# A change to a kernel

A Trainium2 kernel in raw Bass. Each change is traced through the code before it is run; then its result is given, and at the end why.

## The inputs

From the reference program:

~~~python
D_MODEL = 1024
BATCH = 1
SEQ = 256
DEPTH = 2
DEC_BATCH = 1
DEC_SEQ = 32
PAST_LEN = 256
CHUNK = 64
D_RNN = D_MODEL
RNN_BLOCKS = 16
RNN_BW = D_RNN // RNN_BLOCKS
CONV_W = 4
RG_C = 8.0
HEAD_DIM = 64
N_Q_HEADS = D_MODEL // HEAD_DIM
N_KV_HEADS = 2
GQA = N_Q_HEADS // N_KV_HEADS
WINDOW = 128
WIN_CHUNKS = WINDOW // CHUNK
ROPE_THETA = 10000.0
N_EXPERTS = 64
TOP_K = 8
N_GROUPS = 8
TOPK_GROUPS = 4
D_EXPERT = 256
D_SHARED = 256
ROUTED_SCALE = 2.5
MOE_BLOCK = 128
DN_ALPHA = (2 * DEPTH) ** 0.25
DN_BETA = (8 * DEPTH) ** -0.25
LN_EPS = 1e-5
Q_OFF = D_RNN
K_OFF = Q_OFF + N_Q_HEADS * HEAD_DIM
V_OFF = K_OFF + N_KV_HEADS * HEAD_DIM
GR_OFF = V_OFF + N_KV_HEADS * HEAD_DIM
GA_OFF = GR_OFF + D_MODEL
IN_COLS = GA_OFF + D_MODEL
kernel_name = 'hawk_swa_moe_streaming_step'
~~~

The reference program's inputs, by name, type and shape:

~~~text
x_prompt: float32 [1, 256, 1024]
x_sample: float32 [1, 32, 1024]
cache_k: float32 [2, 1, 128, 2, 64]
cache_v: float32 [2, 1, 128, 2, 64]
state_h: float32 [2, 1, 1024]
state_conv: float32 [2, 1, 3, 1024]
w_in: float32 [2, 1024, 4352]
conv_w: float32 [2, 4, 1024]
conv_b: float32 [2, 1024]
w_a: float32 [2, 16, 64, 64]
b_a: float32 [2, 1024]
w_x: float32 [2, 16, 64, 64]
b_x: float32 [2, 1024]
a_param: float32 [2, 1024]
sinks: float32 [2, 16]
w_br_rnn: float32 [2, 1024, 1024]
w_br_attn: float32 [2, 1024, 1024]
w_out: float32 [2, 1024, 1024]
ln1_g: float32 [2, 1024]
ln1_b: float32 [2, 1024]
w_router: float32 [2, 1024, 64]
e_bias: float32 [2, 64]
w1: float32 [2, 64, 1024, 256]
w3: float32 [2, 64, 1024, 256]
w2: float32 [2, 64, 256, 1024]
ws1: float32 [2, 1024, 256]
ws3: float32 [2, 1024, 256]
ws2: float32 [2, 256, 1024]
ln2_g: float32 [2, 1024]
ln2_b: float32 [2, 1024]
~~~

## The kernel

This version passes the check below. Parts that the changes do not touch are left out, as marked.

~~~python
from contextlib import ExitStack
import concourse.bass as bass
from concourse import mybir
F32 = mybir.dt.float32
F32R = mybir.dt.float32r
I32 = mybir.dt.int32
ALU = mybir.AluOpType
ACT = mybir.ActivationFunctionType
AX_X = mybir.AxisListType.X
P = 128
D = 1024
KC = D // P
TP, TS = 256, 32
T = TP + TS
TOK = [(0, 128), (128, 128), (256, 32)]
NT = len(TOK)
HD = 64
NQ = D // HD
NKV = 2
CONV_W = 4
RG_C = 8.0
NE, TOPK, NG, TOPG = 64, 8, 8, 4
EPG = NE // NG
DE = 256
ME = DE // P
ROUTED_SCALE = 2.5
SCALE = HD ** -0.5
WIN = 128
PAST = 256
CHUNK = 64
LN_EPS = 1e-5
Q_OFF, K_OFF = D, 2 * D
V_OFF = K_OFF + NKV * HD
GR_OFF = V_OFF + NKV * HD
GA_OFF = GR_OFF + D
CAP = 64
SWAP = (0, 1, 5, 6)
QUAD = 4
NQUAD = NE // QUAD
MAX_ROUNDS = -(-T // CAP)
XC = (CONV_W - 1) + TP + (CONV_W - 1) + TS
US = TP + (CONV_W - 1)
U = US + TS
V_CW, V_CB, V_BA, V_BX, V_AP, V_G1, V_B1, V_G2, V_B2, V_H0, V_CS = 0, 4, 5, 6, 7, 8, 9, 10, 11, 12, 13
NV = 16
CONSTS = dict(ident=P, upper=P, ones=P, mask=3 * P, cos=T, sin=T, iota=QUAD * CAP, pads=4, thr=MAX_ROUNDS - 1, valid=NT, blank=NT)
C_AT, _n = {}, 0
for _k, _w in CONSTS.items():
    C_AT[_k] = _n
    _n += _w
NCONST = _n
BIG = 1.0e30
MARK = -3.0e38
Z_RNN, Z_Q, Z_K, Z_V, Z_LRU, Z_GATE, Z_OUT, Z_FILL1, Z_SH2, Z_FILL2, Z_N = 0, 8, 16, 17, 18, 34, 50, 58, 66, 74, 82
Z_HALF = Z_N // 2
Z_FIRST = KC // 2
PIECES = ([("in", 256 * j) for j in range(4)] + [("q", j) for j in range(4)] + [("in", K_OFF)]
# ... lines 58 to 60 left out
ND = len(PIECES)
D_IN, D_Q, D_KV, D_G, D_BR, D_OUT, D_ROUTER = 0, 4, 8, 9, 17, 25, 29
RING = 3
DMAS = {"q": 4, "br_attn": 2}
SLOT_INC = [sum(16 * DMAS.get(PIECES[d][0], 1) for d in range(s, ND, RING)) for s in range(RING)]
VECTOR_DMAS, CACHED_DMAS = 11, 6
EXPERTS_AFTER = (D_G, D_G + 2, D_G + 4, D_BR, D_BR + 2, D_BR + 4)
GATES_AHEAD = ((0, 1), (2, 3), (4,))
GATES_WITH = ((5, 6), (7,), (8,), (9, 10), (11,), (12, 13), (14,), (15,))
H_WITH = 2
FREE = 1
def piece_landed(L, d):
    return L * SLOT_INC[d % RING] + sum(16 * DMAS.get(PIECES[x][0], 1) for x in range(d % RING, d + 1, RING))
def z_count(L, i):
    return Z_FIRST + L * Z_HALF + i // 2
def build(nc, inp, out, depth, alpha):
    with ExitStack() as ctx:
        def sb(name, shape, dt=F32, scope=ctx):
            return scope.enter_context(nc.sbuf_tensor(name, shape, dt))
        def sem(name):
            return ctx.enter_context(nc.semaphore(name))
        ps = ctx.enter_context(nc.psum_tensor("ps", [P, 8, 512], F32))
        cst = sb("cst", [P, NCONST])
        C = {k: cst[:, C_AT[k]:C_AT[k] + w] for k, w in CONSTS.items()}
# ... lines 85 to 89 left out
        gperm_all = sb("gperm_all", [P, depth, 2, KC])
        ebias_all = sb("ebias_all", [P, depth, NE])
        sink_all = sb("sink_all", [P, depth, NQ])
        kcT_all = sb("kcT_all", [P, depth, WIN])
# ... lines 94 to 98 left out
        mv = sb("mv", [P, NT, 2])
        gate = sb("gate", [P, NT, NE])
        rank = sb("rank", [P, NT, NE])
        rounds = sb("rounds", [P, 2], I32)
        small = sb("small", [P, 4, depth, KC])
# ... lines 104 to 112 left out
        S = sb("S", [P, 2, 2, 3 * P], scope=s1)
# ... lines 114 to 151 left out
        sel = sb("sel", [P, NT, NE], scope=s2b)
        score = sb("score", [P, NT, NE], scope=s2b)
        tr = sb("tr", [P, NT, 8], scope=s2b)
        rs = sb("rs", [P, 8], scope=s2b)
        hs = sb("hs", [P, ME, T], scope=s2b)
# ... lines 157 to 181 left out
        own = sem("dve_own")
# ... lines 183 to 230 left out
        sh_ready = sem("sh_ready")
        sh_silu = sem("sh_silu")
        sh_hid = sem("sh_hid")
# ... lines 234 to 252 left out
        def wait_piece_used(eng, L, d):
# ... lines 254 to 270 left out
            else:
                eng.wait_ge(sh_ready, L * 2 + (1 if kind == "s1" else 2))
                return
            eng.wait_ge(z_ready[i % 2], z_count(L, i) + 1)
        def carry_wait(eng):
            eng.sem_inc(wait_carried[eng.engine], 1)
# ... lines 277 to 312 left out
            def load_w13(L, i, es):
                for e in es:
                    at = L * NE + i * QUAD + e
                    for j, w in enumerate(("w1", "w3")):
                        src = inp[w].rearrange("l e (p k) c -> (l e) p (k c)", k=KC)[bass.ds(at, 1)]
                        sp.dma_start(experts[:, e, j, :], src.rearrange("o p x -> p (o x)")).then_inc(w13_in[e], 16)
            def load_w2(L, i, u):
                for e in (2 * u, 2 * u + 1):
                    at = L * NE + i * QUAD + e
                    src = inp["w2"].rearrange("l e (m p) c -> (l e) p m c", p=P)[bass.ds(at, 1)]
                    dst = experts[:, e, 2, :].rearrange("p (m c) -> p m c", m=ME)
                    sp.dma_start(dst, src.rearrange("o p m c -> p (o m) c")).then_inc(w2_in[e], 16)
# ... lines 325 to 393 left out
        def _(pe):
            mm, transpose = nc.tensor.matmul, nc.tensor.transpose
            def bank_of(L, i):
                pe.wait_ge(z_free[i % 2], z_count(L, i))
                return ps[:, i % 2, :]
            def over_features(bank, d, col, rhs, n):
                w = dense[:, d % RING, :].rearrange("p (k c) -> p k c", k=KC)
                for k in range(KC):
                    last = mm(bank[:, 0:n], w[:, k, col:col + P], rhs(k), start=k == 0, stop=k == KC - 1)
                return last
            def piece(L, d):
                pe.wait_ge(dense_in[d % RING], piece_landed(L, d))
            def fill_xT(wait):
                for c in range(KC):
                    wait(c)
                    for t, (at, n) in enumerate(TOK):
                        last = transpose(ps[:, c % 2, at:at + n], tok[0:n, t, c * P:c * P + P], ident[0:n, 0:n])
                    last.then_inc(z_ready[c % 2], 1)
            def to_tokens(src):
                for t, (at, n) in enumerate(TOK):
                    for h in range(2):
                        for c in range(4):
                            last = transpose(ps[0:n, 2 + 2 * t + h, c * P:c * P + P], src[:, 4 * h + c, at:at + n], ident)
                        last.then_inc(tok_ps, 1)
# ... lines 418 to 420 left out
            pe.wait_ge(x_in, 32)
            fill_xT(lambda c: pe.wait_ge(z_free[c % 2], c // 2) if c >= 2 else None)
            pe.wait_ge(vectors_in, VECTOR_DMAS * 16)
            pe.wait_ge(cached_in, CACHED_DMAS * 16)
# ... lines 425 to 432 left out
            for L in range(depth):
# ... lines 434 to 436 left out
                for m in range(KC):
                    if m % 2 == 0:
                        piece(L, D_IN + m // 2)
                    over_features(bank_of(L, Z_RNN + m), D_IN + m // 2, m % 2 * P, xk, T).then_inc(z_ready[m % 2], 1)
                for c in range(KC):
                    if c % 2 == 0:
                        piece(L, D_Q + c // 2)
                    over_features(bank_of(L, Z_Q + c), D_Q + c // 2, c % 2 * P, xk, T).then_inc(z_ready[c % 2], 1)
                piece(L, D_KV)
                over_features(bank_of(L, Z_K), D_KV, 0, xk, T).then_inc(z_ready[Z_K % 2], 1)
                bank = bank_of(L, Z_V)
                w = dense[:, D_KV % RING, :].rearrange("p (k c) -> p k c", k=KC)
# ... lines 449 to 453 left out
                for c in range(KC):
                    pe.wait_ge(u_ready, L * KC + c + 1)
                    for j in range(2):
                        bank = bank_of(L, Z_LRU + 2 * c + j)
                        mm(bank[:, 0:U], wax[:, j, c, :], u_[:, c, :], start=True, stop=True).then_inc(z_ready[j], 1)
                def gate_chunks(ms):
                    for m in ms:
                        if m % 2 == 0:
                            piece(L, D_G + m // 2)
                        over_features(bank_of(L, Z_GATE + m), D_G + m // 2, m % 2 * P, xk, T).then_inc(z_ready[m % 2], 1)
                def pair_scores(c):
                    if c == 0:
                        pe.wait_ge(s_exp, L * (KC + 1) + 1)
                    else:
                        pe.wait_ge(s_masked, L * KC + c)
                    for h in range(2):
                        lo, hi = h * HD, h * HD + HD
                        mm(ps[:, 2 + h, 0:TP], qT[lo:hi, c, P:TP], kT[lo:hi, 0:TP], start=True, stop=True)
                        last = mm(ps[:, 2 + h, TP:TP + P], qT[lo:hi, c, 0:P], kT[lo:hi, 0:P], start=True, stop=True)
                    last.then_inc(s_scores, 1)
                pe.wait_ge(q_ready, L * (KC + 1) + KC + 1)
                transpose(ps[:, 7, 0:P], kT[:, TP - WIN:TP], ident)
                transpose(ps[0:TS, 7, P:2 * P], kT[:, TP:T], ident).then_inc(out_rows, 1)
                for h in range(2):
                    lo, hi = h * HD, h * HD + HD
                    for a in range(2):
                        for i in range(4):
                            q = qT[lo:hi, 4 * a + i, TP:T]
                            o = ps[32 * i:32 * i + 32, 2 + h, a * 160:a * 160 + 160]
                            mm(o[:, 0:WIN], q, kcT_all[lo:hi, L, :], start=True, stop=True)
                            last = mm(o[:, WIN:WIN + TS], q, kT[lo:hi, TP:T], start=True, stop=True)
                last.then_inc(s_scores, 1)
                gate_chunks(GATES_AHEAD[0])
# ... lines 487 to 497 left out
                for h in range(2):
# ... lines 499 to 501 left out
                    for a in range(2):
                        o = ps[lo:hi, 6, a * P:a * P + P]
                        mm(o, vc_all[:, L, lo:hi], pt[:, a * P:a * P + P], start=True, stop=False)
                        last = mm(o, v[0:TS, 2, lo:hi], ptn[0:TS, a * P:a * P + P], start=False, stop=True)
                last.then_inc(s_o, 1)
                gate_chunks(GATES_AHEAD[2])
                def pair_output(c):
                    n = L * (KC + 1) + c + 1
                    pe.wait_ge(s_pT_kept, n + 1)
                    pe.wait_ge(o_ready, n)
                    for h in range(2):
                        lo, hi = h * HD, h * HD + HD
                        pt = PTa[:, c % 2, h, :]
                        mm(ps[lo:hi, 6, P:2 * P], v[:, 0, lo:hi], pt[:, 0:P], start=True, stop=False)
                        mm(ps[lo:hi, 6, P:2 * P], v[:, 1, lo:hi], pt[:, P:2 * P], start=False, stop=True)
                        last = mm(ps[lo:hi, 6, 0:P], v[:, 0, lo:hi], pt[:, 2 * P:3 * P], start=True, stop=True)
                    last.then_inc(s_o, 1)
                for c in range(KC):
# ... lines 520 to 540 left out
                for j in range(KC // 2):
                    for i, (src, sig) in enumerate(((hT, br_rnn_ready), (qT, br_ready))):
                        if j == 0 and i == 1:
                            pe.wait_ge(o_ready, (L + 1) * (KC + 1))
                        piece(L, D_BR + 2 * j + i)
                        for m in (2 * j, 2 * j + 1):
                            if m >= 2 and i == 0:
                                pe.wait_ge(br_used, L * KC + m - 1)
                            over_features(ps[:, 2 + 2 * i + m % 2, :], D_BR + 2 * j + i, m % 2 * P,
                                          lambda k: src[:, k, :], T).then_inc(sig, 1)
                pe.wait_ge(br_used, (L + 1) * KC)
                for m in range(KC):
                    if m % 2 == 0:
                        piece(L, D_OUT + m // 2)
                    over_features(bank_of(L, Z_OUT + m), D_OUT + m // 2, m % 2 * P, lambda k: mT[:, k, :], T)\
                        .then_inc(z_ready[m % 2], 1)
                for b in range(2):
                    pe.wait_ge(z_free[b], z_count(L, Z_OUT + KC))
                pe.wait_ge(out_kept, 2 * L + 2)
                to_tokens(yP)
                pe.wait_ge(tok_act, (2 * L + 1) * NT)
                pe.wait_ge(tok_dve, 2 * L + 1)
                fill_xT(lambda c: bank_of(L, Z_FILL1 + c))
                piece(L, D_ROUTER)
                for b in range(2):
                    pe.wait_ge(z_free[b], z_count(L, Z_FILL1 + KC))
                w = dense[:, D_ROUTER % RING, 0:KC * NE].rearrange("p (k c) -> p k c", k=KC)
                for t, (at, n) in enumerate(TOK):
                    for k in range(KC):
                        last = mm(ps[0:n, 2, t * NE:t * NE + NE], xT[:, k, at:at + n], w[:, k, :], start=k == 0, stop=k == KC - 1)
                last.then_inc(logits, 1)
                def shared_up(j):
                    piece(L, D_ROUTER + 1 + j)
                    for m in range(ME):
                        last = over_features(ps[:, 4 + 2 * j + m, :], D_ROUTER + 1 + j, m * P, xk, T)
                    last.then_inc(sh_ready, 1)
                shared_up(0)
                pe.wait_ge(sel_ready, L + 1)
                for t in range(NT):
                    o = ps[:, 3, t * NE:t * NE + NE]
                    for x in range(t):
                        mm(o, C["ones"], sel[:, x, :], start=x == 0, stop=False)
                    mm(o, C["upper"], sel[:, t, :], start=t == 0, stop=True)
                for t in range(NT):
                    last = mm(ps[:, 3, NT * NE:(NT + 1) * NE], C["ones"], sel[:, t, :], start=t == 0, stop=t == NT - 1)
                last.then_inc(ranks, 1)
                shared_up(1)
                def shared_down():
                    d = D_ROUTER + 3
                    piece(L, d)
                    pe.wait_ge(sh_hid, (L + 1) * 2)
                    w = dense[:, d % RING, :].rearrange("p (m c) -> p m c", m=ME)
                    for c in range(KC):
                        bank = bank_of(L, Z_SH2 + c)
                        for m in range(ME):
                            last = mm(bank[:, 0:T], w[:, m, c * P:c * P + P], hs[:, m, :], start=m == 0, stop=m == ME - 1)
                        last.then_inc(z_ready[c % 2], 1)
                    for b in range(2):
                        pe.wait_ge(z_free[b], z_count(L, Z_SH2 + KC))
                def gather(n, added, js=range(4)):
                    pe.wait_ge(oh_ready, n + 1)
                    pe.wait_ge(c_added, FREE + added * KC)
                    for j in js:
                        for k in (2 * j, 2 * j + 1):
                            o = ps[:, SWAP[j], k % 2 * 256:k % 2 * 256 + 256]
                            x = slice(k * P, k * P + P)
                            if k == 0:
                                pe.wait_ge(xh_ready, (L + 1) * NT)
                                pe.wait_ge(xl_ready, (L + 1) * NT)
                            if k == 4:
                                pe.wait_ge(sh_hid, (L + 1) * ME)
                            for t in range(NT - 1):
                                mm(o, xh[:, t, x], oh[:, t, :], start=t == 0, stop=False)
                                mm(o, xl[:, t, x], oh[:, t, :], start=False, stop=False)
                            last = mm(o, xh[:, NT - 1, x], oh[:, NT - 1, :], start=False, stop=True)
                        last.then_inc(xg_full, 1)
                def up(n, u):
                    pe.wait_ge(xg_kept, n * 4 + 4)
                    pe.wait_ge(hidT_ready, FREE + n * 2 + u)
                    for e in (2 * u, 2 * u + 1):
                        pe.wait_ge(w13_in[e], (n + 1) * 32)
                    for k in range(KC):
                        for e in (2 * u, 2 * u + 1):
                            last = mm(ps[e % 2 * CAP:(e % 2 + 1) * CAP, 2, :], xg[:, k, e * CAP:e * CAP + CAP],
                                      experts[:, e, 0:2, k * DE:k * DE + DE], start=k == 0, stop=k == KC - 1)
                    last.then_inc(w13_done, 1)
                def turn(n, u):
                    pe.wait_ge(hid_ready, FREE + n * 2 + u + 1)
                    for m in range(ME):
                        last = transpose(ps[:, 2, m * P:m * P + P], hid[:, m * P:m * P + P], ident)
                    last.then_inc(hid_turned, 1)
                def down(n, u):
                    pe.wait_ge(hidT_ready, FREE + n * 2 + u + 1)
                    pe.wait_ge(yl_ready, FREE + (n * 2 + u) * 2)
                    for e in (2 * u, 2 * u + 1):
                        pe.wait_ge(w2_in[e], (n + 1) * 16)
                    for b in range(2):
                        for m in range(ME):
                            for e in (2 * u, 2 * u + 1):
                                last = mm(ps[e % 2 * CAP:(e % 2 + 1) * CAP, 3 + b, :], hidT[:, m, e % 2 * CAP:(e % 2 + 1) * CAP],
                                          experts[:, e, 2, m * D + b * 512:m * D + b * 512 + 512], start=m == 0, stop=m == ME - 1)
                        last.then_inc(w2_done, 1)
                def slots_to_tokens(n, u):
                    pe.wait_ge(og_ready, n + 1)
                    pe.wait_ge(ohT_ready, FREE + n * 2 + u)
                    for t in range(NT):
                        last = transpose(ps[:, 7, t * P:t * P + P], og[:, t, u * P:u * P + P], ident)
                    last.then_inc(ohT_full, 1)
                def combine(n, cs=range(KC)):
                    pe.wait_ge(ohT_ready, FREE + n * 2 + 2)
                    pe.wait_ge(yl_ready, FREE + n * 4 + 4)
                    for c in cs:
                        if c >= len(SWAP):
                            pe.wait_ge(c_added, FREE + n * KC + c - len(SWAP) + 1)
                        o = ps[:, SWAP[c % len(SWAP)], 0:T]
                        for u in range(2):
                            mm(o, yh[:, u, c * P:c * P + P], ohT[:, u, :], start=u == 0, stop=False)
                            last = mm(o, yl[:, u, c * P:c * P + P], ohT[:, u, :], start=False, stop=u == 1)
                        last.then_inc(c_full, 1)
                def quad(n, first=False, last=False):
                    if not first:
                        up(n, 0)
                        combine(n - 1, range(0, 4))
                    turn(n, 0)
                    if not first:
                        combine(n - 1, range(4, KC))
                    slots_to_tokens(n, 0)
                    down(n, 0)
                    up(n, 1)
                    if not last:
                        gather(n + 1, n, range(2))
                    turn(n, 1)
                    if not last:
                        gather(n + 1, n, range(2, 4))
                    slots_to_tokens(n, 1)
                    down(n, 1)
                def round_of(q, meanwhile=None):
                    gather(q, q)
                    up(q, 0)
                    if meanwhile:
                        meanwhile()
                    quad(q, first=True)
                    with pe.Fori(1, NQUAD - 1) as i:
                        quad(q + i)
                    quad(q + (NQUAD - 1), last=True)
                    combine(q + (NQUAD - 1))
                    pe.reg_add(done, done, NQUAD)
                round_of(pe.snap(done), meanwhile=shared_down)
                pe.wait_ge(rounds_set, L + 1)
                carry_wait(pe)
                nr = pe.value_load(rounds[0:1, 0:1], min_val=1, max_val=MAX_ROUNDS)
                pe.reg_mov(rounds_reg, nr)
                with pe.If_ne(rounds_reg, 1), pe.Fori(1, nr):
                    round_of(pe.snap(done))
                pe.wait_ge(c_added, FREE + pe.snap(done) * KC)
                to_tokens(ffT)
                pe.wait_ge(tok_act, (2 * L + 2) * NT)
# ... lines 698 to 703 left out
        def _(act):
            activation = nc.scalar.activation
            act.sem_inc(hidT_ready, FREE)
            def rows_of(w, at, n):
                act.dma_start(raw[at * KC:(at + n) * KC, 0, :, :], w).then_inc(vectors_in, 16)
# ... lines 709 to 714 left out
            def z_item(L, i):
                act.wait_ge(z_ready[i % 2], z_count(L, i) + 1)
                return ps[:, i % 2, :]
# ... lines 718 to 720 left out
            def norm_rows(L, k):
                def root(t):
                    n = TOK[t][1]
                    act.wait_ge(var_ready, (2 * L + k) * NT + (t + 1))
                    activation(mv[0:n, t, 1:2], mv[0:n, t, 1:2], ACT.Sqrt).then_inc(dev_ready, 1)
                root(0)
                for t, (at, n) in enumerate(TOK):
# ... lines 728 to 733 left out
                    last.then_inc(tok_act, 1)
            def norm_back(L, g, b, first):
                for c in range(0, KC, 2):
                    bank = z_item(L, first + c)
                    activation(xT[:, c, :], bank[:, 0:T], ACT.Identity, bias=prm_all[:, L, b * KC + c:b * KC + c + 1],
                               scale=prm_all[:, L, g * KC + c:g * KC + c + 1]).then_inc(z_free[0], 1)
# ... lines 740 to 745 left out
            for L in range(depth):
# ... lines 747 to 758 left out
                def keep_gates(ms):
                    for m in ms:
                        bank = z_item(L, Z_GATE + m)
                        dst = gr_s[:, m, :] if m < KC else ga_s[:, m - KC, :]
                        activation(dst, bank[:, 0:T], ACT.Tanh, scale=0.5).then_inc(z_free[m % 2], 1)
# ... lines 764 to 791 left out
                def exponentials(c):
                    w = c % 2
                    act.wait_ge(s_max, L * (KC + 1) + c + 2)
                    for b, (lo, hi) in enumerate(((0, TP), (TP, TP + P))):
                        for h in range(2):
                            x = 2 * b + h
                            activation(S[:, w, h, lo:hi], S[:, w, h, lo:hi], ACT.Exp, bias=ats[:, w, 1, x:x + 1],
                                       scale=SCALE, accum_out=ats[:, w, 2, x:x + 1])
                    activation(ats[:, w, 4, :], ats[:, w, 3, :], ACT.Exp).then_inc(s_exp, 1)
                exponentials(0)
                for c in range(KC):
# ... lines 803 to 814 left out
                    act.wait_ge(s_pT, n + 1)
                    act.wait_ge(s_o, L * (KC + 1) + max(c, 1))
                    activation(PTa[:, w, 0, :], ps[:, 4, 0:3 * P], ACT.Copy)
                    activation(PTa[:, w, 1, :], ps[:, 5, 0:3 * P], ACT.Copy).then_inc(s_pT_kept, 1)
                norm_rows(L, 0)
                norm_back(L, V_G1, V_B1, Z_FILL1)
                for t, (at, n) in enumerate(TOK):
                    act.wait_ge(tok_act, (2 * L) * NT + (t + 1))
                    if t == NT - 1:
                        act.wait_ge(tok_dve, 2 * L + 1)
                    activation(xh[0:n, t, :].rearrange("p (k f) -> p f k", k=KC),
                               tok[0:n, t, :].rearrange("p (f k) -> p f k", k=KC), ACT.Copy).then_inc(xh_ready, 1)
                act.wait_ge(logits, L + 1)
                act.wait_ge(score_clear, L + 1)
                activation(score[:, 0:2, :], ps[:, 2, 0:2 * NE].rearrange("p (t e) -> p t e", t=2), ACT.Sigmoid)
                activation(score[0:TS, 2, :], ps[0:TS, 2, 2 * NE:3 * NE], ACT.Sigmoid).then_inc(score_ready, 1)
                act.wait_ge(kv_stored, (L + 1) * 64)
                act.wait_ge(sh_ready, L * 2 + 1)
                for m in range(ME):
                    activation(hs[:, m, :], ps[:, 4 + m, 0:T], ACT.Silu).then_inc(sh_silu, 1)
                def keep_gathered(n, js=range(4)):
                    act.wait_ge(w13_done, FREE + n * 2)
                    for j in js:
                        act.wait_ge(xg_full, FREE + n * 4 + (j + 1))
                        for k in (2 * j, 2 * j + 1):
                            last = activation(xg[:, k, :], ps[:, SWAP[j], k % 2 * 256:k % 2 * 256 + 256], ACT.Identity,
                                              bias=gperm_all[:, L, 1, k:k + 1], scale=gperm_all[:, L, 0, k:k + 1])
                        last.then_inc(xg_kept, 1)
                def silu(n, u):
                    p = n * 2 + u
                    act.wait_ge(w13_done, FREE + p + 1)
                    act.wait_ge(hid_turned, FREE + p)
                    activation(hid[:, :], ps[:, 2, 0:DE], ACT.Silu).then_inc(silu_done, 1)
                def keep_hidden(n, u):
                    p = n * 2 + u
                    act.wait_ge(w2_done, FREE + p * 2)
                    act.wait_ge(hid_turned, FREE + p + 1)
                    activation(hidT[:, :, :].rearrange("p m s -> p (m s)"), ps[:, 2, 0:ME * P], ACT.Copy).then_inc(hidT_ready, 1)
                def high_part(n, u):
                    p = n * 2 + u
                    act.wait_ge(ohT_ready, FREE + p + 1)
                    act.wait_ge(c_full, FREE + n * KC)
                    for b in range(2):
                        act.wait_ge(w2_done, FREE + p * 2 + (b + 1))
                        activation(yh[:, u, 512 * b:512 * b + 512], ps[:, 3 + b, :], ACT.Identity, scale=gsl[:, u:u + 1])\
                            .then_inc(yh_ready, 1)
                def quad(n, last=False):
                    silu(n, 0)
                    keep_hidden(n, 0)
                    high_part(n, 0)
                    silu(n, 1)
                    if not last:
                        keep_gathered(n + 1, range(2))
                    keep_hidden(n, 1)
                    if not last:
                        keep_gathered(n + 1, range(2, 4))
                    high_part(n, 1)
                def round_of(q):
                    keep_gathered(q)
                    with act.Fori(0, NQUAD - 1) as i:
                        quad(q + i)
                    quad(q + (NQUAD - 1), last=True)
                    act.reg_add(done, done, NQUAD)
                round_of(act.snap(done))
# ... lines 879 to 891 left out
        def _(dve):
            V = nc.vector
            steps = [0]
            def link(ins, plain=False):
                steps[0] += 1
                ins.then_inc(own, 1)
                dve.wait_ge(own, steps[0])
                if plain:
                    carry_wait(dve)
            def z_item(L, i):
                dve.wait_ge(z_ready[i % 2], z_count(L, i) + 1)
                return ps[:, i % 2, :]
# ... lines 904 to 914 left out
            e, s_, s2_, p_ = (small[:, j, :, :] for j in range(4))
            link(V.tensor_scalar(e, ap, -1.0, None, ALU.mult))
            V.tensor_tensor(e, e, ap, ALU.min).then_inc(neg_abs, 1)
            def decay_rates():
                dve.wait_ge(exp_abs, 1)
                link(V.tensor_scalar(s2_, e, 2.0, None, ALU.add))
                link(V.reciprocal(s2_, s2_))
                link(V.tensor_tensor(s_, e, s2_, ALU.mult))
                link(V.tensor_tensor(s2_, s_, s_, ALU.mult))
                link(V.tensor_scalar(p_, s2_, 1.0 / 17, 1.0 / 15, ALU.mult, ALU.add))
                for k in (13, 11, 9, 7, 5, 3, 1):
                    link(V.tensor_tensor(p_, p_, s2_, ALU.mult))
                    link(V.tensor_scalar(p_, p_, 1.0 / k, None, ALU.add))
                link(V.scalar_tensor_tensor(p_, p_, 2.0, s_, ALU.mult, ALU.mult))
                link(V.tensor_scalar(s_, ap, -1.0, 0.0, ALU.mult, ALU.max))
                link(V.tensor_tensor(p_, p_, s_, ALU.add))
                V.tensor_scalar(c8[:, 0, :, :], p_, -RG_C, None, ALU.mult)
                V.tensor_scalar(c8[:, 1, :, :], p_, RG_C, None, ALU.mult).then_inc(decay_set, 1)
            def sink_tables():
                dve.wait_ge(cached_in, CACHED_DMAS * 16)
                for l in range(depth):
                    sk = sink_all[:, l, :].rearrange("p (h c) -> p c h", h=2)
                    V.tensor_copy(sinkP[:, l, :, 0, :], sk)
                    last = V.tensor_copy(sinkP[:, l, :, 1, :], sk)
                link(last)
                for l in range(depth):
                    for i in range(4):
                        x = slice(32 * i, 32 * i + 32)
                        last = V.tensor_copy(sinkS[x, l, :, :], sinkP[x, l, i:KC:4, 0, :].rearrange("p a h -> p h a"))
                link(last)
            def stats(L, k, eps):
                count = [(2 * L + k) * 4 * NT]
                def stat(ins, plain=False):
                    count[0] += 1
                    ins.then_inc(stat_own, 1)
                    dve.wait_ge(stat_own, count[0])
                    if plain:
                        carry_wait(dve)
                def moments(t, n):
                    for h in range(2):
                        dve.wait_ge(tok_ps, (2 * L + k) * 2 * NT + (2 * t + h + 1))
                        stat(V.bn_stats(stats_of[0:n, t, h, :], ps[0:n, 2 + 2 * t + h, :]), plain=h == 1)
                    stat(V.bn_aggr(mv[0:n, t, :], stats_of[0:n, t, :, :]))
                    V.tensor_scalar(mv[0:n, t, 1:2], mv[0:n, t, 1:2], eps, None, ALU.add).then_inc(var_ready, 1)
                def deviation(t, n):
                    dve.wait_ge(dev_ready, (2 * L + k) * NT + (t + 1))
                    stat(V.reciprocal(mv[0:n, t, 1:2], mv[0:n, t, 1:2]))
                    V.scalar_tensor_tensor(mv[0:n, t, 0:1], mv[0:n, t, 0:1], -1.0, mv[0:n, t, 1:2], ALU.mult, ALU.mult)\
                        .then_inc(norm_set, 1)
# ... lines 964 to 970 left out
                V.tensor_scalar(tok[0:n, t, 0:512], ps[0:n, 2 + 2 * t, :], mv[0:n, t, 1:2], mv[0:n, t, 0:1],
                                ALU.mult, ALU.add).then_inc(tok_dve, 1)
            def norm_back(L, g, b, first):
                for c in range(1, KC, 2):
                    bank = z_item(L, first + c)
                    V.tensor_scalar(xT[:, c, :], bank[:, 0:T], prm_all[:, L, g * KC + c:g * KC + c + 1],
                                    prm_all[:, L, b * KC + c:b * KC + c + 1], ALU.mult, ALU.add).then_inc(z_free[1], 1)
# ... lines 978 to 980 left out
            for L in range(depth):
# ... lines 982 to 1018 left out
                def soften(w, sinks, n):
                    m, nm, dif = ats[:, w, 0, :], ats[:, w, 1, :], ats[:, w, 3, :]
                    link(V.scalar_tensor_tensor(m, m, SCALE, sinks, ALU.mult, ALU.max))
                    link(V.tensor_scalar(nm, m, -1.0, None, ALU.mult))
                    V.tensor_tensor(dif, sinks, nm, ALU.add).then_inc(s_max, 1)
                def normalise(w, parts, n):
                    dve.wait_ge(s_exp, n)
                    den, rd = ats[:, w, 2, :], ats[:, w, 0, :]
                    link(V.tensor_tensor(den, den, ats[:, w, 4, :], ALU.add))
                    link(V.reciprocal(rd, den))
                    for x, s in enumerate(parts):
                        last = V.tensor_scalar(s, s, rd[:, x:x + 1], None, ALU.mult)
                    last.then_inc(s_norm, 1)
# ... lines 1032 to 1048 left out
                def mask_and_max(c):
                    w = c % 2
                    dve.wait_ge(s_scores, L * (KC + 1) + c + 2)
                    dve.wait_ge(s_pT, L * (KC + 1) + max(c, 1))
                    for h in range(2):
                        last = V.tensor_tensor(S[:, w, h, :], ps[:, 2 + h, 0:3 * P], C["mask"], ALU.add)
                    last.then_inc(s_masked, 1)
                    dve.wait_ge(s_masked, L * KC + c + 1)
                    V.tensor_reduce(ats[:, w, 0, 0:2], S[:, w, :, 0:TP], AX_X, ALU.max)
                    link(V.tensor_reduce(ats[:, w, 0, 2:4], S[:, w, :, TP:TP + P], AX_X, ALU.max))
                    soften(w, sinkP[:, L, c, :, :].rearrange("p b h -> p (b h)"), n)
                mask_and_max(0)
# ... lines 1061 to 1071 left out
                def keep_output(c):
                    dve.wait_ge(s_o, L * (KC + 1) + c + 2)
                    V.tensor_copy(qT[:, c, 0:TP], ps[:, 6, 0:TP]).then_inc(o_ready, 1)
# ... lines 1075 to 1116 left out
                dve.wait_ge(score_ready, L + 1)
                link(V.tensor_tensor(rt[:, :, :], score[:, :, :], b3(ebias_all[:, L, :], NE), ALU.add), plain=True)
                for t in range(NT):
                    for g in range(NG):
                        last = V.max(m8[:, t, g, :], rt[:, t, g * EPG:(g + 1) * EPG])
                link(last)
                link(V.tensor_tensor(gsp[:, :, 0:NG], m8[:, :, :, 0], m8[:, :, :, 1], ALU.add), plain=True)
                for t in range(NT):
                    last = V.max(g8[:, t, :], gsp[:, t, 0:NG])
                link(last)
                link(V.tensor_copy(tr[:, :, 0:TOPG], g8[:, :, 0:TOPG]), plain=True)
                for t in range(NT):
                    last = V.match_replace(gs2[:, t, :], tr[:, t, :], gsp[:, t, :], MARK)
                link(last)
                link(V.tensor_scalar(gm[:, :, :], gs2[:, :, 0:NG], MARK, None, ALU.is_equal))
                r4 = lambda x: x.rearrange("p t (g e) -> p t g e", g=NG)
                gb = gm[:, :, :].rearrange("p t (g o) -> p t g o", o=1).to_broadcast((P, NT, NG, EPG))
                link(V.tensor_tensor(r4(rt[:, :, :]), r4(rt[:, :, :]), gb, ALU.mult))
                link(V.tensor_scalar(gm[:, :, :], gm[:, :, :], BIG, -BIG, ALU.mult, ALU.add))
                link(V.tensor_tensor(r4(rt[:, :, :]), r4(rt[:, :, :]), gb, ALU.add), plain=True)
                for t in range(NT):
                    last = V.max(t8[:, t, :], rt[:, t, :])
                link(last, plain=True)
                for t in range(NT):
                    last = V.match_replace(rt2[:, t, :], t8[:, t, :], rt[:, t, :], MARK)
                link(last)
                link(V.tensor_scalar(rt2[:, :, :], rt2[:, :, :], MARK, None, ALU.is_equal))
                valid = C["valid"].rearrange("p (t o) -> p t o", o=1)
                V.tensor_tensor(sel[:, :, :], rt2[:, :, :], valid.to_broadcast((P, NT, NE)), ALU.mult).then_inc(sel_ready, 1)
                dve.wait_ge(sel_ready, L + 1)
                link(V.tensor_tensor(gate[:, :, :], score[:, :, :], sel[:, :, :], ALU.mult))
                link(V.tensor_reduce(rs[:, 0:NT], gate[:, :, :], AX_X, ALU.add))
                link(V.tensor_tensor(rs[:, 0:NT], rs[:, 0:NT], C["blank"], ALU.add))
                link(V.reciprocal(rs[:, 0:NT], rs[:, 0:NT]))
                rb = rs[:, 0:NT].rearrange("p (t o) -> p t o", o=1).to_broadcast((P, NT, NE))
                V.scalar_tensor_tensor(gate[:, :, :], gate[:, :, :], ROUTED_SCALE, rb, ALU.mult, ALU.mult).then_inc(gate_ready, 1)
                dve.wait_ge(ranks, L + 1)
                link(V.scalar_tensor_tensor(rank[:, :, :], ps[:, 3, 0:NT * NE].rearrange("p (t e) -> p t e", t=NT), 1.0,
                                            sel[:, :, :], ALU.add, ALU.mult))
                link(V.tensor_scalar(rank[:, :, :], rank[:, :, :], -1.0, None, ALU.add))
                link(V.tensor_copy(rank[TS:2 * TS, NT - 1, :], rank[0:TS, NT - 1, :]))
                def one_hot(n, i):
                    dve.wait_ge(xg_full, FREE + n * 4)
                    shape = (P, NT, QUAD, CAP)
                    a = C["iota"].rearrange("p (o e s) -> p o e s", o=1, e=QUAD).to_broadcast(shape)
                    b = rank[:, :, bass.ds(i * QUAD, QUAD)].rearrange("p t (e o) -> p t e o", o=1).to_broadcast(shape)
                    V.tensor_tensor(oh[:, :, :].rearrange("p t (e s) -> p t e s", e=QUAD), a, b, ALU.is_equal)\
                        .then_inc(oh_ready, 1)
                def gated(n, i):
                    dve.wait_ge(oh_ready, n + 1)
                    dve.wait_ge(ohT_full, FREE + n * 2)
                    shape = (P, NT, QUAD, CAP)
                    a = oh[:, :, :].bitcast(F32).rearrange("p t (e s) -> p t e s", e=QUAD)
                    b = gate[:, :, bass.ds(i * QUAD, QUAD)].rearrange("p t (e o) -> p t e o", o=1).to_broadcast(shape)
                    V.tensor_tensor(og[:, :, :].rearrange("p t (e s) -> p t e s", e=QUAD), a, b, ALU.mult).then_inc(og_ready, 1)
                def hidden(n, u):
                    p = n * 2 + u
                    dve.wait_ge(silu_done, p + 1)
                    V.tensor_tensor(hid[:, :], ps[:, 2, DE:2 * DE], hid[:, :], ALU.mult).then_inc(hid_ready, 1)
                def keep_turned(n, u):
                    dve.wait_ge(ohT_full, FREE + n * 2 + (u + 1))
                    V.tensor_reduce(gsl[:, u:u + 1], ps[:, 7, 0:T], AX_X, ALU.add)
                    V.tensor_scalar(ohT[:, u, :], ps[:, 7, 0:T], 0.0, None, ALU.is_gt).then_inc(ohT_ready, 1)
                def low_part(n, u):
                    p = n * 2 + u
                    for b in range(2):
                        dve.wait_ge(yh_ready, p * 2 + (b + 1))
                        x = slice(512 * b, 512 * b + 512)
                        V.scalar_tensor_tensor(yl[:, u, x], ps[:, 3 + b, :], gsl[:, u:u + 1], yh[:, u, x].bitcast(F32),
                                               ALU.mult, ALU.subtract).then_inc(yl_ready, 1)
                def add_output(n):
                    dve.wait_ge(c_added, FREE + n * KC)
                    for c in range(KC):
                        dve.wait_ge(c_full, FREE + n * KC + (c + 1))
                        V.tensor_tensor(ffT[:, c, :], ps[:, SWAP[c % len(SWAP)], 0:T], ffT[:, c, :], ALU.add).then_inc(c_added, 1)
                def quad(n, i, first=False, last=False, hidden0=True):
                    if hidden0:
                        hidden(n, 0)
                    if not first:
                        add_output(n - 1)
                    keep_turned(n, 0)
                    if not last:
                        one_hot(n + 1, i + 1)
                    low_part(n, 0)
                    hidden(n, 1)
                    keep_turned(n, 1)
                    if not last:
                        gated(n + 1, i + 1)
                    low_part(n, 1)
                def meanwhile():
                    link(V.tensor_reduce(rs[:, 4:5], ps[:, 3, NT * NE:(NT + 1) * NE], AX_X, ALU.max))
                    link(V.tensor_scalar(rt[:, 0, 0:MAX_ROUNDS - 1], C["thr"], rs[:, 4:5], None, ALU.is_lt))
                    link(V.tensor_reduce(rs[:, 5:6], rt[:, 0, 0:MAX_ROUNDS - 1], AX_X, ALU.add))
                    V.tensor_scalar(rounds[:, 0:1], rs[:, 5:6], 1.0, None, ALU.add).then_inc(rounds_set, 1)
                    dve.wait_ge(rounds_set, L + 1)
                    dve.wait_ge(sh_ready, L * 2 + 2)
                    for m in range(ME):
                        dve.wait_ge(sh_silu, L * ME + m + 1)
                        V.tensor_tensor(hs[:, m, :], ps[:, 6 + m, 0:T], hs[:, m, :], ALU.mult).then_inc(sh_hid, 1)
                    hidden(q, 0)
                    for c in range(KC):
                        bank = z_item(L, Z_SH2 + c)
                        V.scalar_tensor_tensor(ffT[:, c, :], xT[:, c, :], alpha, bank[:, 0:T], ALU.mult, ALU.add)\
                            .then_inc(z_free[c % 2], 1)
                    for b in range(2):
                        dve.wait_ge(z_free[b], z_count(L, Z_SH2 + KC))
                def round_of(q, first=False):
                    one_hot(q, 0)
                    gated(q, 0)
                    if first:
                        meanwhile()
                    quad(q, 0, first=True, hidden0=not first)
                    with dve.Fori(1, NQUAD - 1) as i:
                        quad(q + i, i)
                    quad(q + (NQUAD - 1), NQUAD - 1, last=True)
                    add_output(q + (NQUAD - 1))
                    V.tensor_scalar(rank[:, :, :], rank[:, :, :], -float(CAP), None, ALU.add).then_inc(next_round, NQUAD)
                    dve.wait_ge(next_round, q + NQUAD)
                    dve.reg_add(done, done, NQUAD)
                q = dve.snap(done)
                round_of(q, first=True)
                dve.wait_ge(rounds_set, L + 1)
                carry_wait(dve)
                nr = dve.value_load(rounds[0:1, 0:1], min_val=1, max_val=MAX_ROUNDS)
                dve.reg_mov(rounds_reg, nr)
                with dve.If_ne(rounds_reg, 1), dve.Fori(1, nr):
                    round_of(dve.snap(done))
# ... lines 1244 to 1248 left out
def _constants():
    import numpy as np
    f = np.float32
    c = np.zeros((P, NCONST), f)
    put = lambda k, x: c.__setitem__((slice(None), slice(C_AT[k], C_AT[k] + CONSTS[k])), x)
    row, col = np.arange(P)[:, None], np.arange(P)[None, :]
    put("ident", row == col)
    put("upper", row < col)
    put("ones", 1.0)
    q, kw = row // CHUNK, np.arange(TP)[None, :] // CHUNK
    wide = np.where((kw <= q + 2) & (kw >= q), 0.0, -BIG)
    narrow = np.where(col // CHUNK <= q, 0.0, -BIG)
# ... lines 1261 to 1263 left out
    pos = np.concatenate([np.arange(TP), PAST + np.arange(TS)]).astype(f)
    ang = (pos[None, :] * inv[np.arange(P) % half][:, None]).astype(f)
    put("cos", np.cos(ang))
    put("sin", np.where(row % HD < half, 1.0, -1.0) * np.sin(ang))
    put("iota", np.arange(QUAD * CAP)[None, :] % CAP)
    put("pads", np.array([[4e30, 3e30, 2e30, 1e30]]))
    put("thr", CAP * np.arange(1, MAX_ROUNDS)[None, :])
    rows = np.stack([np.arange(P) < n for _, n in TOK], 1)
    put("valid", rows)
    put("blank", ~rows)
    return c
def kernel(**inputs):
# ... lines 1276 to 1280 left out
    depth = arrays["w_in"].shape[0]
    nc = bacc.Bacc("TRN2", target_bir_lowering=False, num_devices=1)
    inp = {k: nc.dram_tensor("in_" + k, a.shape, mybir.dt.from_np(a.dtype), kind="ExternalInput").ap() for k, a in arrays.items()}
    kv = lambda t: (depth, 1, t, NKV, HD)
# ... lines 1285 to 1287 left out
    out = {k: nc.dram_tensor("out_" + k, s, F32, kind="ExternalOutput").ap() for k, s in shapes.items()}
# ... lines 1289 to 1292 left out
~~~

## The check

Each version is built for the chip and then run in the instruction-level simulator with its race detector on. The run must end, and the outputs must be finite and agree with the reference within bounds. A version can fail by a data race, a semaphore race, a deadlock, NaN or inf, wrong values, a read of memory that it has not written, or a refusal by the build. The simulator fills memory that was never written with NaN and refuses most reads of bytes that still belong to an earlier tile. The race detector takes semaphore waits and drains, with what follows from them, as order. Queue order serves between TensorE's matmuls and transposes, except in the row-tile case below; on another engine it does not order a compute instruction's write after an earlier compute instruction's read, whatever the distance. It also counts as data races, when nothing orders them, two engines on one PSUM bank and 32-partition quadrant, reads included; two matmuls from different row tiles of one tiling mode into one bank and quadrant; and two Pool instructions in which different Q7 cores both read or both write the same 16 partitions, the cores being counted from each operand's start partition. A wait on an engine's compute instruction covers its earlier compute instructions. Most reads of SBUF or PSUM bytes last written under another tensor's name are refused, padding included.

## Change 1, to the kernel above

~~~diff
--- before.py
+++ after.py
@@ -35,6 +35,7 @@
 GA_OFF = GR_OFF + D
 CAP = 64
 SWAP = (0, 1, 5, 6)
+SHARED = ((4, 7), (3, 5))
 QUAD = 4
 NQUAD = NE // QUAD
 MAX_ROUNDS = -(-T // CAP)
@@ -569,22 +570,24 @@
                     for k in range(KC):
                         last = mm(ps[0:n, 2, t * NE:t * NE + NE], xT[:, k, at:at + n], w[:, k, :], start=k == 0, stop=k == KC - 1)
                 last.then_inc(logits, 1)
-                def shared_up(j):
-                    piece(L, D_ROUTER + 1 + j)
-                    for m in range(ME):
-                        last = over_features(ps[:, 4 + 2 * j + m, :], D_ROUTER + 1 + j, m * P, xk, T)
-                    last.then_inc(sh_ready, 1)
-                shared_up(0)
+                def shared_up(j, m):
+                    if m == 0:
+                        piece(L, D_ROUTER + 1 + j)
+                    last = over_features(ps[:, SHARED[j][m], :], D_ROUTER + 1 + j, m * P, xk, T)
+                    if m == ME - 1:
+                        last.then_inc(sh_ready, 1)
+                for m in range(ME):
+                    shared_up(0, m)
                 pe.wait_ge(sel_ready, L + 1)
                 for t in range(NT):
-                    o = ps[:, 3, t * NE:t * NE + NE]
+                    o = ps[:, 2, t * NE:t * NE + NE]
                     for x in range(t):
                         mm(o, C["ones"], sel[:, x, :], start=x == 0, stop=False)
                     mm(o, C["upper"], sel[:, t, :], start=t == 0, stop=True)
                 for t in range(NT):
-                    last = mm(ps[:, 3, NT * NE:(NT + 1) * NE], C["ones"], sel[:, t, :], start=t == 0, stop=t == NT - 1)
+                    last = mm(ps[:, 3, 512 - NE:512], C["ones"], sel[:, t, :], start=t == 0, stop=t == NT - 1)
                 last.then_inc(ranks, 1)
-                shared_up(1)
+                shared_up(1, 0)
                 def shared_down():
                     d = D_ROUTER + 3
                     piece(L, d)
@@ -607,8 +610,6 @@
                             if k == 0:
                                 pe.wait_ge(xh_ready, (L + 1) * NT)
                                 pe.wait_ge(xl_ready, (L + 1) * NT)
-                            if k == 4:
-                                pe.wait_ge(sh_hid, (L + 1) * ME)
                             for t in range(NT - 1):
                                 mm(o, xh[:, t, x], oh[:, t, :], start=t == 0, stop=False)
                                 mm(o, xl[:, t, x], oh[:, t, :], start=False, stop=False)
@@ -657,14 +658,18 @@
                             mm(o, yh[:, u, c * P:c * P + P], ohT[:, u, :], start=u == 0, stop=False)
                             last = mm(o, yl[:, u, c * P:c * P + P], ohT[:, u, :], start=False, stop=u == 1)
                         last.then_inc(c_full, 1)
-                def quad(n, first=False, last=False):
+                def quad(n, first=False, last=False, meanwhile=None):
                     if not first:
                         up(n, 0)
                         combine(n - 1, range(0, 4))
                     turn(n, 0)
                     if not first:
                         combine(n - 1, range(4, KC))
+                    if meanwhile:
+                        pe.wait_ge(sh_silu, (L + 1) * ME)
                     slots_to_tokens(n, 0)
+                    if meanwhile:
+                        meanwhile()
                     down(n, 0)
                     up(n, 1)
                     if not last:
@@ -678,8 +683,8 @@
                     gather(q, q)
                     up(q, 0)
                     if meanwhile:
-                        meanwhile()
-                    quad(q, first=True)
+                        shared_up(1, 1)
+                    quad(q, first=True, meanwhile=meanwhile)
                     with pe.Fori(1, NQUAD - 1) as i:
                         quad(q + i)
                     quad(q + (NQUAD - 1), last=True)
@@ -831,7 +836,7 @@
                 act.wait_ge(kv_stored, (L + 1) * 64)
                 act.wait_ge(sh_ready, L * 2 + 1)
                 for m in range(ME):
-                    activation(hs[:, m, :], ps[:, 4 + m, 0:T], ACT.Silu).then_inc(sh_silu, 1)
+                    activation(hs[:, m, :], ps[:, SHARED[0][m], 0:T], ACT.Silu).then_inc(sh_silu, 1)
                 def keep_gathered(n, js=range(4)):
                     act.wait_ge(w13_done, FREE + n * 2)
                     for j in js:
@@ -1151,7 +1156,7 @@
                 rb = rs[:, 0:NT].rearrange("p (t o) -> p t o", o=1).to_broadcast((P, NT, NE))
                 V.scalar_tensor_tensor(gate[:, :, :], gate[:, :, :], ROUTED_SCALE, rb, ALU.mult, ALU.mult).then_inc(gate_ready, 1)
                 dve.wait_ge(ranks, L + 1)
-                link(V.scalar_tensor_tensor(rank[:, :, :], ps[:, 3, 0:NT * NE].rearrange("p (t e) -> p t e", t=NT), 1.0,
+                link(V.scalar_tensor_tensor(rank[:, :, :], ps[:, 2, 0:NT * NE].rearrange("p (t e) -> p t e", t=NT), 1.0,
                                             sel[:, :, :], ALU.add, ALU.mult))
                 link(V.tensor_scalar(rank[:, :, :], rank[:, :, :], -1.0, None, ALU.add))
                 link(V.tensor_copy(rank[TS:2 * TS, NT - 1, :], rank[0:TS, NT - 1, :]))
@@ -1189,12 +1194,13 @@
                     for c in range(KC):
                         dve.wait_ge(c_full, FREE + n * KC + (c + 1))
                         V.tensor_tensor(ffT[:, c, :], ps[:, SWAP[c % len(SWAP)], 0:T], ffT[:, c, :], ALU.add).then_inc(c_added, 1)
-                def quad(n, i, first=False, last=False, hidden0=True):
-                    if hidden0:
+                def quad(n, i, first=False, last=False, begun=False):
+                    if not begun:
                         hidden(n, 0)
                     if not first:
                         add_output(n - 1)
-                    keep_turned(n, 0)
+                    if not begun:
+                        keep_turned(n, 0)
                     if not last:
                         one_hot(n + 1, i + 1)
                     low_part(n, 0)
@@ -1204,16 +1210,17 @@
                         gated(n + 1, i + 1)
                     low_part(n, 1)
                 def meanwhile():
-                    link(V.tensor_reduce(rs[:, 4:5], ps[:, 3, NT * NE:(NT + 1) * NE], AX_X, ALU.max))
+                    link(V.tensor_reduce(rs[:, 4:5], ps[:, 3, 512 - NE:512], AX_X, ALU.max))
                     link(V.tensor_scalar(rt[:, 0, 0:MAX_ROUNDS - 1], C["thr"], rs[:, 4:5], None, ALU.is_lt))
                     link(V.tensor_reduce(rs[:, 5:6], rt[:, 0, 0:MAX_ROUNDS - 1], AX_X, ALU.add))
                     V.tensor_scalar(rounds[:, 0:1], rs[:, 5:6], 1.0, None, ALU.add).then_inc(rounds_set, 1)
                     dve.wait_ge(rounds_set, L + 1)
+                    hidden(q, 0)
                     dve.wait_ge(sh_ready, L * 2 + 2)
                     for m in range(ME):
                         dve.wait_ge(sh_silu, L * ME + m + 1)
-                        V.tensor_tensor(hs[:, m, :], ps[:, 6 + m, 0:T], hs[:, m, :], ALU.mult).then_inc(sh_hid, 1)
-                    hidden(q, 0)
+                        V.tensor_tensor(hs[:, m, :], ps[:, SHARED[1][m], 0:T], hs[:, m, :], ALU.mult).then_inc(sh_hid, 1)
+                    keep_turned(q, 0)
                     for c in range(KC):
                         bank = z_item(L, Z_SH2 + c)
                         V.scalar_tensor_tensor(ffT[:, c, :], xT[:, c, :], alpha, bank[:, 0:T], ALU.mult, ALU.add)\
@@ -1225,7 +1232,7 @@
                     gated(q, 0)
                     if first:
                         meanwhile()
-                    quad(q, 0, first=True, hidden0=not first)
+                    quad(q, 0, first=True, begun=first)
                     with dve.Fori(1, NQUAD - 1) as i:
                         quad(q + i, i)
                     quad(q + (NQUAD - 1), NQUAD - 1, last=True)
~~~

### Trace

1. The hunks, in order.
- Constants: new `SHARED = ((4, 7), (3, 5))`, PSUM banks for the shared expert's two up products.
- PE `shared_up(j, m)`: one m per call. j=0 goes to banks 4, 7 (was 4, 5), and j=1 to banks 3, 5 (was 6, 7). `sh_ready` rises only at m=1.
- PE ranks: rank products go to bank 2, columns 0:192 (was bank 3). The count goes to bank 3, columns 448:512 (was 192:256). `shared_up(1, 0)` follows.
- PE `gather`: the `sh_hid` wait at k==4 goes.
- PE `quad`: takes `meanwhile`, waits on `sh_silu` before `slots_to_tokens(n, 0)`, and runs `shared_down` before `down`.
- PE `round_of`: `shared_up(1, 1)` after `up(q, 0)`.
- ACT: SiLU reads banks 4, 7.
- DVE: rank read from bank 2, count read from bank 3 columns 448:512.
- DVE: `hidden(q, 0)` moves before the `sh_ready` wait, `keep_turned(q, 0)` moves into `meanwhile`, and `quad` takes `begun`.

2. Shapes and operands. `512 - NE:512` is 448:512, 64 columns, inside the 512-float bank. `shared_up` writes 288 columns, 0:288. The count bytes and the product bytes in bank 3 are disjoint. All new operands are PSUM outputs of matmuls or PSUM reads by ACT or DVE, each with one PSUM tensor input. Every one is fp32. Nothing here is illegal.

3. Bank 2: can rank products land on logits still being read? The logits are written at bank 2, columns 0:192. ACT's sigmoids read them and the last does `.then_inc(score_ready, 1)`. DVE waits `score_ready, L + 1`, later increments `sel_ready`, and PE does `pe.wait_ge(sel_ready, L + 1)` before the new writes. The wait on ACT's last sigmoid covers the first. For t=0 the only product is `upper`, for t=1 one `ones` product precedes it, and for t=2 two do. Each group finishes before the next starts, so cleared written-bits cost nothing.

4. Bank 2 against the first `up`. DVE's rank read is inside a `link`, so it is complete before `one_hot(q, 0)` is issued. `gather(q, q)` waits `oh_ready, n + 1`, and `up(q, 0)` comes after it. The `oh_ready` wait closes this for bank 2.

5. Bank 3: count against `shared_up(1, 0)`. The PE order is
`last = mm(ps[:, 3, 512 - NE:512], ...)`, `last.then_inc(ranks, 1)`, `shared_up(1, 0)`.
The call does `piece(L, D_ROUTER + 1 + j)`, a wait on `dense_in` for piece 31 in slot 31 % 3 = 1, and then eight matmuls into `ps[:, 3, 0:288]`. The DVE order after `dve.wait_ge(ranks, L + 1)` is: the rank op from bank 2, subtract one, the copy, `one_hot(q, 0)`, `gated(q, 0)`, and then
`link(V.tensor_reduce(rs[:, 4:5], ps[:, 3, 512 - NE:512], AX_X, ALU.max))`.
Question: what keeps this read apart from the eight writes?

6. Direction one, write after read. PE would have to wait on something DVE raises after the reduce. Between `ranks` and the first matmul into bank 3 the only printed wait is `dense_in`. DVE's first increment after the reduce, apart from `own`, is `rounds_set`, and PE waits on that only after `round_of`. `oh_ready` in `gather` comes after `shared_up(1, 0)` in PE order and before the reduce in DVE order, so it gives nothing. The loader's rule for piece 31 is partly in `wait_piece_used`, which is partly left out. Slot 1 previously held piece 28, an output-projection piece consumed before the router, and no printed line ties its release to this reduce.

7. Direction two, read after write. DVE would have to wait on a PE increment raised after those matmuls. `shared_up(1, 0)` has m=0, so `if m == ME - 1` is false and it increments nothing. The next `sh_ready` increment is in `shared_up(1, 1)`. DVE waits `sh_ready, L * 2 + 2` only after the reduce and after `hidden(q, 0)`. In between, `one_hot` waits `xg_full, FREE + n * 4` and `gated` waits `ohT_full, FREE + n * 2`. For L=0, q=0 these are FREE counts. For L=1 they are totals of the last layer's work. `gated` also waits DVE's own `oh_ready`. None covers the new matmuls.

8. So the reduce and the eight matmuls touch bank 3, all four quadrants, with nothing between them. The columns differ (448:512 against 0:288), but the Trainium skill's PSUM page says a collision goes by bank and quadrant, disjoint columns included, and that the hardware raises an error instead of arbitrating. The check counts the same pair as a data race. The reduce waits only on `ranks`, which lies ahead of those matmuls in the PE queue. It holds in layer 0 and layer 1. The values of the count would not be overwritten, so this is the bank conflict alone.

9. Removed `sh_hid` wait in `gather`. It guarded banks 5 and 6: k=4,5 use `SWAP[2]` = 5 and k=6,7 use `SWAP[3]` = 6. Now the first SiLU reads 4 and 7, and the second product sits in 3 and, later, 5. `shared_up(1, 1)` writes bank 5 after `up(q, 0)`, whose `xg_kept, n * 4 + 4` wait covers ACT's read of gathered bank 5. That part is ordered.

10. Banks 4, 7 and 3 afterwards. The first `slots_to_tokens` writes bank 7 after `sh_silu, (L + 1) * ME`, which covers ACT's read of bank 7. `down(q, 0)` writes 3 and 4 after `shared_down`, whose `sh_hid, (L + 1) * 2` wait covers DVE's multiplies from 3 and 5. The next round's gather starts after the same wait.

11. Could the moves deadlock? PE: `up(q, 0)`, `shared_up(1, 1)`, `turn` (needs `hid_ready`), transposes, `shared_down`. DVE: `hidden(q, 0)` needs `silu_done`, which ACT gives after `up`. Then come `sh_ready`, the products, `keep_turned(q, 0)` needing `ohT_full`, and the `z_item` reads. PE reaches `slots_to_tokens` from `hid_ready`, `sh_silu` and `og_ready`, all raised earlier. No cycle appears. With `begun=True`, `hidden` and `keep_turned` are each run once. In the loop trips and the last quad `begun` is False, so the counts match. Later rounds call `quad` with `meanwhile=None`.

12. Weighing. The moved expert work in steps 9 to 11 is ordered. The unordered pair of steps 5 to 8 is independent of timing, because no printed semaphore joins the two instructions in either direction, and it is met in layer 0 before any output exists. Forecast: a data race, the PSUM bank 3 conflict between DVE's count reduce and PE's `shared_up(1, 0)`.

Verdict before the run: it fails with a data race (chance of passing: 4 in 100).

### Result

The version failed with a data race.

~~~text
PsumBankConflict: PSUM bank conflict (core 0): DVE READ(ps) and the earlier PE WRITE(ps) both use PSUM bank 3, partitions 0-31, and nothing orders them: the earlier instruction is PE instruction #808 and engine DVE is only synchronized with PE instructions through #800.
Prior Instruction I-1476 :  PE Matmult out=[dt.float32@ps_set+1536:[[4096, 128], [1, 288]]] in=[dt.float32@xT_set+2016:[[2304, 128], [1, 288]], dt.float32@dense_set+3840:[[6144, 128], [1, 128]]] start_tensor_calc=False stop_tensor_calc=True tile_size=(128, 128) tile_position=(0, 0) 
Current Instruction I-7349 : DVE TensorReduce out=[dt.float32@rs_set+4:[[8, 128], [1, 1]]] in=[dt.float32@ps_set+1984:[[4096, 128], [1, 64]]] op=AluOpType.max axis=AxisListType.X  update:S[dve_own]++1
~~~

## Trying a fix

Steps 5 to 8 found it: DVE's I-7349 reads bank 3, synchronized only through PE #800; #808, I-1476, is in `shared_up(1, 0)`. The repair must order read and overwrite: a count in bank 2, reduced before `one_hot`, uses step 4's `oh_ready` and keeps the early product.

~~~diff
--- before.py
+++ after.py
@@ -586,5 +586,5 @@
                     mm(o, C["upper"], sel[:, t, :], start=t == 0, stop=True)
                 for t in range(NT):
-                    last = mm(ps[:, 3, 512 - NE:512], C["ones"], sel[:, t, :], start=t == 0, stop=t == NT - 1)
+                    last = mm(ps[:, 2, NT * NE:(NT + 1) * NE], C["ones"], sel[:, t, :], start=t == 0, stop=t == NT - 1)
                 last.then_inc(ranks, 1)
                 shared_up(1, 0)
@@ -1161,4 +1161,5 @@
                 link(V.tensor_scalar(rank[:, :, :], rank[:, :, :], -1.0, None, ALU.add))
                 link(V.tensor_copy(rank[TS:2 * TS, NT - 1, :], rank[0:TS, NT - 1, :]))
+                link(V.tensor_reduce(rs[:, 4:5], ps[:, 2, NT * NE:(NT + 1) * NE], AX_X, ALU.max))
                 def one_hot(n, i):
                     dve.wait_ge(xg_full, FREE + n * 4)
@@ -1211,5 +1212,4 @@
                     low_part(n, 1)
                 def meanwhile():
-                    link(V.tensor_reduce(rs[:, 4:5], ps[:, 3, 512 - NE:512], AX_X, ALU.max))
                     link(V.tensor_scalar(rt[:, 0, 0:MAX_ROUNDS - 1], C["thr"], rs[:, 4:5], None, ALU.is_lt))
                     link(V.tensor_reduce(rs[:, 5:6], rt[:, 0, 0:MAX_ROUNDS - 1], AX_X, ALU.add))
~~~

The count fills columns 192:256 of bank 2, after the rank groups have ended. Its reduce completes before `one_hot(q, 0)` raises `oh_ready`, which `gather` awaits before `up` rewrites bank 2. Bank 3 then holds only the product, read after `sh_ready`. The number of `own` increments stays the same. The remaining risk is a second fault in the moved shared expert, such as memory in left-out lines shared by `ohT` and `hs`; it weighs moderately. Chance of passing: 84 in 100.

The patched version passed the check.

The pass confirms the reduce's new place: `link` completes it before `one_hot(q, 0)` raises `oh_ready`, so it precedes the rewrite of bank 2 (not run on a chip). This cures the fault and keeps `shared_up(1, 0)` early. It gives up the reduce's place after `gated(q, 0)`: the first `gather` of each layer now waits for it too. The feared clash of `ohT` with `hs` rested on left-out lines and did not show.

## Why change 1 failed

The deciding rule is the check's: two engines on one PSUM bank and 32-partition quadrant need an order, and disjoint columns do not help.

In the original kernel `shared_up(1)` wrote banks 6 and 7. Bank 3 was next written by `down`, behind `hid_ready` from `hidden(q, 0)`, which followed the reduce.

A chip would be harmed when the accesses overlap: the Trainium skill's PSUM page gives `PSUM_COLLISION`, status 1004, and mostly wrong data for the reader.

The trace in hindsight. The forecast of the failure was right, and steps 5 to 8 decided it.

Step 8's "The values of the count would not be overwritten" holds for the stored bytes. The PSUM page adds that a colliding read can still return wrong values, so the round count is at risk on a chip.

Step 6 left the left-out `wait_piece_used` open; the message's "nothing orders them" settles that doubt. Step 12's "before any output exists" is a guess: `kv_stored` is waited on in the ACT queue before the shared expert's first SiLU, and its stores are not printed. The message does not name the layer. The clean findings of steps 9 to 11 fit the patched version, which keeps those lines.

To carry over. When a matmul output moves to another PSUM bank, list every access by another engine, read or write, to that bank in the 32-partition quadrants that the output touches, in any columns. Then find an order that puts the new write after the access, or the access after the write; a semaphore raised just before the new write gives neither by itself.
